# A change to a kernel

A Trainium2 kernel in Tile for eight cores. Each change is traced through the code before it is run; then its result is given, and at the end why.

## The inputs

From the reference program:

~~~python
D_MODEL = 1024
BATCH = 1
SEQ = 256
DEPTH = 2
CTX_LEN = 256
GRID_W = 64
N_MIXERS = 2
N_HEADS = 8
HEAD_DIM = 64
V_DIM = 2 * HEAD_DIM
QK_WIDTH = N_HEADS * 2 * HEAD_DIM
V_WIDTH = N_HEADS * V_DIM
ROPE_THETA = 10000.0
ROPE_PAIRS = HEAD_DIM // 4
N_FOURIER_GROUPS = 4
FOURIER_GROUP = D_MODEL // N_FOURIER_GROUPS
D_FF = 2816
N_MOD = 9
Q_BLOCK = 128
EPS = 1e-6
N_ATTN_LAYERS = (DEPTH + N_MIXERS - 1) // N_MIXERS
N_FOURIER_LAYERS = DEPTH // N_MIXERS
kernel_name = "hybrid_diffattn_fnet_macaron_dit_block"
_drawn_inputs = setup_float32
def setup_float32(seed: int = 0) -> dict:
    key = jax.random.key(0)
    ks = jax.random.split(key, 24)
    nrm = jax.random.normal
    f32 = jnp.float32
    NA, NF = N_ATTN_LAYERS, N_FOURIER_LAYERS
    return {
        "x": nrm(ks[0], (BATCH, SEQ, D_MODEL), f32),
        "c": nrm(ks[1], (BATCH, D_MODEL), f32),
        "ctx": nrm(ks[2], (BATCH, CTX_LEN, D_MODEL), f32),
        "c_ctx": nrm(ks[3], (D_MODEL,), f32),
        "norm_g": 1.0 + 0.05 * nrm(ks[4], (DEPTH, 3, D_MODEL), f32),
        "w_mod": 0.5 * nrm(ks[5], (DEPTH, D_MODEL, N_MOD * D_MODEL), f32) * D_MODEL ** -0.5,
        "b_mod": 0.01 * nrm(ks[6], (DEPTH, N_MOD * D_MODEL), f32),
        "ffn1_w_gu": nrm(ks[7], (DEPTH, D_MODEL, 2 * D_FF), f32) * D_MODEL ** -0.5,
        "ffn1_w_d": nrm(ks[8], (DEPTH, D_FF, D_MODEL), f32) * D_FF ** -0.5,
        "ffn2_w_gu": nrm(ks[9], (DEPTH, D_MODEL, 2 * D_FF), f32) * D_MODEL ** -0.5,
        "ffn2_w_d": nrm(ks[10], (DEPTH, D_FF, D_MODEL), f32) * D_FF ** -0.5,
        "attn_w_qkv": nrm(ks[11], (NA, D_MODEL, 2 * QK_WIDTH + V_WIDTH), f32) * D_MODEL ** -0.5,
        "attn_w_o": nrm(ks[12], (NA, V_WIDTH, D_MODEL), f32) * V_WIDTH ** -0.5,
        "attn_q_g": 1.0 + 0.05 * nrm(ks[13], (NA, HEAD_DIM), f32),
        "attn_k_g": 1.0 + 0.05 * nrm(ks[14], (NA, HEAD_DIM), f32),
        "attn_lam_q1": 0.1 * nrm(ks[15], (NA, HEAD_DIM), f32),
        "attn_lam_k1": 0.1 * nrm(ks[16], (NA, HEAD_DIM), f32),
        "attn_lam_q2": 0.1 * nrm(ks[17], (NA, HEAD_DIM), f32),
        "attn_lam_k2": 0.1 * nrm(ks[18], (NA, HEAD_DIM), f32),
        "attn_sub_g": 1.0 + 0.05 * nrm(ks[19], (NA, V_DIM), f32),
        "fourier_w": nrm(ks[20], (NF, D_MODEL, D_MODEL), f32) * D_MODEL ** -0.5,
    }
def setup_float32(seed=0):
    import zlib
    import numpy as np
    out = dict(_drawn_inputs(seed))
    spreads = {}
    factors = {'norm_g': 2.694,
     'b_mod': 3.318,
     'attn_q_g': 8.0,
     'attn_k_g': 8.0,
     'attn_lam_q1': 6.559,
     'attn_lam_k1': 8.0,
     'attn_lam_q2': 6.974,
     'attn_lam_k2': 8.0,
     'attn_sub_g': 4.837}
    for name, (base, spread) in spreads.items():
        noise = np.random.default_rng([zlib.crc32(name.encode()), seed]).standard_normal(out[name].shape)
        drawn = base * np.exp(spread * noise) if base else spread * noise
        out[name] = __import__('jax').numpy.asarray(drawn.astype(out[name].dtype))
    for name, factor in factors.items():
        out[name] = (out[name] * factor).astype(out[name].dtype)
    return out
def setup_inputs():
    return {k: jnp.asarray(v).astype(jnp.bfloat16) for k, v in setup_float32(0).items()}
~~~

## The kernel

This version passes the check below.

~~~python
import math
import numpy as np
import ml_dtypes
import concourse.bass as bass
from concourse import mybir
A8 = ("core_a", "core_b", "hbm")
ALU = mybir.AluOpType
AF = mybir.ActivationFunctionType
AX = mybir.AxisListType
F32, F16, BF, I32 = mybir.dt.float32, mybir.dt.float16, mybir.dt.bfloat16, mybir.dt.int32
GRP = [list(range(8))]
FF = 352
MT = ((0, 128), (128, 128), (256, 96))
def input_shard_spec():
    return {
        "c": (None, A8),
        "c_ctx": (A8,),
        "w_mod": (None, A8, None),
        "ffn1_w_d": (None, A8, None),
        "ffn2_w_d": (None, A8, None),
        "attn_w_o": (None, A8, None),
        "fourier_w": (None, None, A8),
    }
def _consts():
    n = np.arange(256)
    ang = 2 * np.pi * np.outer(n, n) / 256
    C = (np.cos(ang) / 16).reshape(2, 128, 256).transpose(1, 0, 2).reshape(128, 512)
    S = (np.sin(ang) / 16).reshape(2, 128, 256).transpose(1, 0, 2).reshape(128, 512)
    ident = np.eye(128)
    perm = np.zeros((128, 128))
    for p in range(128):
        perm[p ^ 16, p] = 1.0
    k16 = np.concatenate([ident, perm, C, S, -S], axis=1).astype(np.float16)
    blk = np.kron(np.eye(2), np.ones((64, 64))) / 64
    kbf = np.concatenate([ident, blk, np.full((128, 128), 1 / 1024), np.full((128, 128), 1 / 128)], axis=1)
    kbf = kbf.astype(ml_dtypes.bfloat16)
    rows = np.repeat(np.arange(4, dtype=np.float32), 64)
    cols = np.tile(np.arange(64, dtype=np.float32), 4)
    inv = (10000.0 ** (-(np.arange(16, dtype=np.float32) / 16))).astype(np.float32)
    a = np.concatenate([rows[:, None] * inv, cols[:, None] * inv], axis=-1).reshape(256, 2, 16)
    cos, sin = np.cos(a), np.sin(a)
    ct = np.zeros((128, 256), np.float32)
    st = np.zeros((128, 256), np.float32)
    for p in range(128):
        ax, hh, i = (p // 32) % 2, (p // 16) % 2, p % 16
        ct[p] = cos[:, ax, i]
        st[p] = sin[:, ax, i] * (-1.0 if hh == 0 else 1.0)
    kf = np.concatenate([ct, st], axis=1).astype(np.float32)
    return k16, kbf, kf
def kernel(tc, ins, outs):
    nc = tc.nc
    V, S, P, T, Y = nc.vector, nc.scalar, nc.gpsimd, nc.tensor, nc.sync
    ET = mybir.EngineType
    NOSYNC = mybir.DependencyInfo(mybir.DependencyClass.NoSync, mybir.DependencyReason.DATA)
    SYNC = mybir.DependencyInfo(mybir.DependencyClass.Sync, mybir.DependencyReason.DATA)
    c16, cbf, cf = _consts()
    d16, dbf, dfl = nc.inline_tensor(c16, name="k16"), nc.inline_tensor(cbf, name="kbf"), nc.inline_tensor(cf, name="kfl")
    pid = Y.partition_id()
    with tc.sbuf_pool(name="sb", bufs=1) as sb, tc.sbuf_pool(name="wk", bufs=2) as wk, tc.psum_pool(name="ps", bufs=1) as ps, tc.manual_schedule(engines={ET.PE, ET.Activation, ET.DVE, ET.SP, ET.Pool}):
        def bank(tag, bufs, dt=F32):
            return ps.tile([128, 512] if dt == F32 else [128, 1024], dt, tag=tag, bufs=bufs, name=tag)
        def gu_bank(dt=F32):
            return bank("gu", 3, dt)
        def dn_bank(dt=F32):
            return bank("dn", 3, dt)
        def sm_bank(dt=F32):
            return bank("sm", 2, dt)
        MW = {"m0": 32, "m1": 64, "m2": 24, "m3": 72}
        order = []
        loads = []
        paced = [False]
        def ld(out, in_, after=None):
            i = Y.dma_start(out=out, in_=in_)
            if paced[0]:
                tc.add_manual_dep(i.ins, loads[-2].ins.name, SYNC, reason="pace")
            if after is not None:
                tc.add_manual_dep(i.ins, after.ins.name, SYNC, reason="pace")
            loads.append(i)
            return i
        craw = sb.tile([128, 2], BF, name="craw")
        wm0 = sb.tile([128, 9216], BF, tag="wm", name="wm0")
        k16 = sb.tile([128, 1792], F16, name="k16s")
        kbf = sb.tile([128, 512], BF, name="kbfs")
        kfl = sb.tile([128, 512], F32, name="kfls")
        id16, perm16 = k16[:, 0:128], k16[:, 128:256]
        idbf, blk64, on1024, on128 = kbf[:, 0:128], kbf[:, 128:256], kbf[:, 256:384], kbf[:, 384:512]
        xt = [wk.tile([128, 1024], BF, tag="rv", bufs=4, name=f"xt{g}") for g in range(4)]
        xo = sb.tile([64, 1024], BF, name="xo")
        bm = sb.tile([72, 2, 128], BF, name="bm")
        ng = sb.tile([48, 128], BF, name="ng")
        tok = [ins["ctx"][0][0:128, :], ins["ctx"][0][128:256, :], ins["x"][0][0:128, :], ins["x"][0][128:256, :]]
        wgu, wd = {}, {}
        def ld_gu(l, f, parts=1):
            w = sb.tile([128, 8, 2, FF], BF, name=f"wgu{l}{f}")
            wgu[l, f] = w
            n = 8 // parts
            out = []
            for j in range(2):
                src = ins[f"ffn{f}_w_gu"][l][:, bass.ds(pid * FF + j * 2816, FF)].rearrange("(k p) f -> p k f", p=128)
                for q in range(parts):
                    out.append(lambda o=w[:, q * n:(q + 1) * n, j, :], s=src[:, q * n:(q + 1) * n, :], **kw: ld(o, s, **kw))
            return out
        def ld_d(l, f):
            w = sb.tile([128, 3, 1024], BF, name=f"wd{l}{f}")
            ld(w[:, 0:2, :], ins[f"ffn{f}_w_d"][l][0:256, :].rearrange("(k p) f -> p k f", p=128))
            ld(w[0:96, 2, :], ins[f"ffn{f}_w_d"][l][256:352, :])
            wd[l, f] = w
        S.dma_start(out=craw[:, 0:1], in_=ins["c"][0].rearrange("(p o) -> p o", o=1))
        S.dma_start(out=craw[:, 1:2], in_=ins["c_ctx"].rearrange("(p o) -> p o", o=1))
        ld(xt[0][:], tok[0])
        ld(k16[:, 0:256], d16[:, 0:256])
        ld(wm0[:, 0:2048], ins["w_mod"][0][:, 0:2048])
        ld(kbf[:], dbf[:, :])
        ld(ng[:], ins["norm_g"].rearrange("l j (a p) -> (l j a) p", p=128))
        ld(bm[:], ins["b_mod"].rearrange("l (b p) -> b l p", p=128))
        ld(xt[1][:], tok[1])
        gu01 = ld_gu(0, 1, 2)
        gu01[0]()
        eps = sb.tile([128, 1], F32, name="eps")
        V.memset(eps[:], 1e-6)
        mhalf = sb.tile([128, 1], F32, name="mhalf")
        V.memset(mhalf[:], -0.5)
        ones1 = sb.tile([1, 128], F32, name="ones1")
        V.memset(ones1[:], 1.0)
        wz = sb.tile([128, 128], F16, name="wz")
        V.memset(wz[:], 0.0)
        def warm(n, tile):
            for _ in range(n):
                T.matmul(tile[:, 0:128], lhsT=wz[:], rhs=wz[:], start=True, stop=True)
        def rsqrt(out, v, w, name):
            t = wk.tile([128, w], F32, tag=f"rs_t{w}", name=name + "t")
            u = wk.tile([128, w], F32, tag=f"rs_u{w}", name=name + "u")
            V.tensor_scalar(out.bitcast(I32), v.bitcast(I32), -0.5, float(0x5F1FFFF9), ALU.mult, ALU.add)
            yield
            V.tensor_tensor(t[:], out, out, ALU.mult)
            yield
            V.scalar_tensor_tensor(u[:], t[:], -0.703952253, v, ALU.mult, ALU.mult)
            yield
            V.scalar_tensor_tensor(out, u[:], 0.703952253 * 2.38924456, out, ALU.add, ALU.mult)
            yield
            V.tensor_tensor(t[:], out, out, ALU.mult)
            yield
            V.scalar_tensor_tensor(u[:], t[:], -0.5, v, ALU.mult, ALU.mult)
            yield
            V.scalar_tensor_tensor(out, u[:], 1.5, out, ALU.add, ALU.mult)
        def run(*gens):
            gens = list(gens)
            while gens:
                for g in list(gens):
                    if next(g, StopIteration) is StopIteration:
                        gens.remove(g)
        def late(g, n):
            for _ in range(n):
                yield
            yield from g
        opened = []
        def out_tile(kind):
            c = kind[0]
            if c == "p":
                return wk.tile([128, 8, 128], F16, tag="rv", bufs=4, name="rv")
            if c == "h":
                return wk.tile([128, 8, 8, 16], F16, tag="hall", bufs=4, name="hall")
            if c == "r":
                return wk.tile([128, 8, 16], F32, tag="rb", bufs=4, name="rb")
            if c == "m":
                return sb.tile([128, 8, MW[kind]], F32, name="mr" + kind)
            if c == "f":
                return sb.tile([128, 8, 2, 16], F16, name="fr")
            return wk.tile([128, 1024], BF, tag="xr", name="oall")
        def view(kind, t):
            if kind[0] == "h":
                return t[:].rearrange("p r a t -> p r (a t)")
            if kind[0] == "f":
                return t[:].rearrange("p a h t -> p a (h t)")
            return t[:]
        def open_next():
            if not order or opened:
                return
            kind = order.pop(0)
            t = out_tile(kind)
            o = view(kind, t)
            cm = tc.collective(replica_groups=GRP, shared_outs=[o], sems=1, stream=kind)
            opened.append((kind, t, o, cm, cm.__enter__()))
        def exchange(kind, in_):
            print("ORD", kind, flush=True)
            order.append(kind)
            open_next()
            k2, t, o, cm, cc = opened.pop()
            assert k2 == kind, (k2, kind)
            c = kind[0]
            pat = dict(rearrange="R p S f -> S p R f") if c in "pf" else dict(repeat="R p f -> S (R p) f" if c == "o" else "R p f -> S p R f")
            inc = cc.remote_dma_broadcast_einops(o, in_, remote_sem=cc.sems[0], **pat)
            cc.wait_inc(cc.sems[0], inc, acquire=[o])
            cm.__exit__(None, None, None)
            open_next()
            return t
        wms = [wm0]
        cs = sb.tile([128, 2], F16, name="cs")
        S.activation(cs[:], craw[:], AF.Silu)
        cop = {}
        def mods_partial(l, b0, b1, nv, name, stream):
            n = b1 - b0
            pm = sm_bank()
            for b in range(b0, b1):
                T.matmul(pm[:, (b - b0) * nv:(b - b0 + 1) * nv], lhsT=wms[l][:, b * 128:(b + 1) * 128], rhs=cs[:, 0:nv], start=True, stop=True)
            mine = sb.tile([128, n * nv], F32, name=name + "p")
            cop[name] = V.tensor_copy(mine[:], pm[:, 0:n * nv])
            return exchange(stream, mine[:])
        bt = sb.tile([128, 2, 72], F32, name="bt")
        gt = sb.tile([128, 2, 3, 8], F32, name="gt")
        md = {(0, 0): sb.tile([128, 9, 8], F32, name="md00"), (0, 1): sb.tile([128, 9, 8], F32, name="md01"), (1, 0): sb.tile([128, 9, 8], F32, name="md10")}
        md16 = {}
        coef = {}
        def mods_finish(l, every, b0, b1, nv):
            n = b1 - b0
            tot = sb.tile([128, n * nv], F32, name=f"mt{l}{b0}")
            V.tensor_reduce(tot[:], every[:].rearrange("p r f -> p f r"), AX.X, ALU.add)
            for v in reversed(range(nv)):
                V.tensor_tensor(md[l, v][:].rearrange("p k a -> p (k a)")[:, b0:b1], tot[:].rearrange("p (n v) -> p n v", v=nv)[:, :, v], bt[:, l, b0:b1], ALU.add)
        def mod_ab(l, v, j):
            a = sb.tile([128, 8], F32, name=f"ca{l}{v}{j}")
            V.scalar_tensor_tensor(a[:], md[l, v][:, 3 * j + 1, :], 1.0, gt[:, l, j, :], ALU.add, ALU.mult)
            coef[l, v, j] = (a, md[l, v][:, 3 * j, :])
        def mod_b16(l, j, vs):
            t = sb.tile([128, 8, len(vs)], F16, name=f"sh{l}{j}")
            for i, v in enumerate(vs):
                V.tensor_scalar(t[:, :, i], md[l, v][:, 3 * j, :], 16.0 if (l, j) == (1, 1) else 1.0, None, ALU.mult)
            md16[l, j] = t
        def mod_gate(l, v, j):
            if j == 1:
                coef[l, v, "g", j] = md[l, v][:, 5, :]
            else:
                g = sb.tile([128, 8], F32, name=f"cg{l}{v}{j}")
                V.tensor_scalar(g[:], md[l, v][:, 3 * j + 2, :], 8.0, None, ALU.mult)
                coef[l, v, "g", j] = g[:]
        ss = [sb.tile([128, 1], F32, name=f"ss{g}") for g in range(4)]
        r0 = [sb.tile([128, 1], F32, name=f"r0{g}") for g in range(4)]
        xT = {}
        def stat(g, eng):
            junk = wk.tile([128, 1024], F16, tag="junk", name="junk")
            if eng is S:
                S.activation(junk[:], xt[g][:], AF.Square, scale=1 / 32, accum_out=ss[g][:])
            else:
                V.scalar_tensor_tensor(junk[:], xt[g][:], 1 / 1024, xt[g][:], ALU.mult, ALU.mult, accum_out=ss[g][:])
            if g == 0:
                V.tensor_scalar(ss[g][:], ss[g][:], 1e-6, None, ALU.add)
                run(rsqrt(r0[g][:], ss[g][:], 1, "r0n"))
            else:
                P.tensor_scalar(ss[g][:], ss[g][:], 1e-6, None, ALU.add)
                P.tensor_tensor(r0[g][:], ss[g][:], mhalf[:], ALU.pow)
        def xnorm(g, split=False):
            xr = wk.tile([128, 1024], F16, tag="xr", name="xr")
            V.tensor_scalar(xr[:], xt[g][:], r0[g][:], None, ALU.mult)
            pxs = [dn_bank(F16), dn_bank(F16)] if split else [dn_bank(F16)] * 2
            for a in range(8):
                T.transpose(pxs[a // 4][:, a * 128:(a + 1) * 128], xr[:, a * 128:(a + 1) * 128], id16)
            xT[g] = pxs
        h0 = [wk.tile([128, 8, 8, 16], F16, tag="hall", bufs=4, name=f"h0{g}").rearrange("p r a t -> p (r a t)").rearrange("p (a q) -> p a q", a=8) for g in range(4)]
        def h0_evac(g, eng):
            a_, b_ = coef[0, 1 if g < 2 else 0, 0]
            for a in KO:
                src = xT[g][a // 4][:, a * 128:(a + 1) * 128]
                if eng is V or (eng is None and a < 4):
                    V.tensor_scalar(h0[g][:, a, :], src, a_[:, a:a + 1], b_[:, a:a + 1], ALU.mult, ALU.add)
                else:
                    S.activation(h0[g][:, a, :], src, AF.Identity, bias=b_[:, a:a + 1], scale=a_[:, a:a + 1])
        KO = (0, 4, 1, 5, 2, 6, 3, 7)
        wp = gu_bank()
        warm(30, wp)
        stat(0, V)
        m00 = mods_partial(0, 0, 16, 2, "m00", "m0")
        xnorm(0, True)
        pb = sm_bank(BF)
        T.transpose(pb[:, 144:192], ng[:], idbf[0:48, 0:48])
        for l in range(2):
            T.transpose(pb[:, l * 72:(l + 1) * 72], bm[:, l, :], idbf[0:72, 0:72])
        V.tensor_copy(gt[:].rearrange("p l j a -> p (l j a)"), pb[:, 144:192])
        V.tensor_copy(bt[:].rearrange("p l b -> p (l b)"), pb[:, 0:144])
        stat(1, S)
        gu01[1](after=cop["m00"])
        gu01[2]()
        gu01[3]()
        ld(xt[2][:], tok[2])
        ld(wm0[:, 2048:4096], ins["w_mod"][0][:, 2048:4096])
        ld(wm0[:, 4096:6144], ins["w_mod"][0][:, 4096:6144])
        ld(xt[3][:], tok[3])
        ld_d(0, 1)
        for g in range(4):
            ld(xo[g * 16:(g + 1) * 16, :], (ins["ctx"][0] if g < 2 else ins["x"][0])[bass.ds(pid * 16 + (g % 2) * 128, 16), :])
        wq = sb.tile([128, 8, 3, 128], BF, name="wq")
        def loads_2(after):
          for j in (1, 2, 0):
            ld(wq[:, :, j, :], ins["attn_w_qkv"][0][:, bass.ds(pid * 128 + j * 1024, 128)].rearrange("(k p) f -> p k f", p=128), after=after if j == 1 else None)
          for j_, nm in enumerate(("attn_q_g", "attn_k_g")):
            for hf in range(2):
                Y.dma_start(out=qkg[hf * 64:(hf + 1) * 64, j_:j_ + 1], in_=ins[nm][0].rearrange("(p o) -> p o", o=1))
          ld(kfl[:], dfl[:, :])
          ld(wm0[:, 6144:9216], ins["w_mod"][0][:, 6144:9216])
          Y.dma_start(out=sg[:], in_=ins["attn_sub_g"][0].rearrange("(p o) -> p o", o=1))
          for j_, nm in enumerate(("attn_lam_q1", "attn_lam_k1", "attn_lam_q2", "attn_lam_k2")):
            Y.dma_start(out=lamv[:, j_, :], in_=ins[nm][:, :])
          ld(wo[:], ins["attn_w_o"][0])
          paced[0] = True
        qkg = sb.tile([128, 2], BF, name="qkg")
        sg = sb.tile([128, 1], BF, name="sg")
        lamv = sb.tile([1, 4, 64], BF, name="lamv")
        wo = sb.tile([128, 1024], BF, name="wo")
        def late_loads(after):
            gu = ld_gu(0, 2, 2)
            gu[0](after=after)
            for i in gu[1:]:
                i()
            ld_d(0, 2)
            ld(k16[:, 256:1792], d16[:, 256:1792])
            ld(wf[:], ins["fourier_w"][0].rearrange("(g k p) f -> p g k f", g=4, p=128))
            wm1 = sb.tile([128, 9216], BF, tag="wm", name="wm1")
            wms.append(wm1)
            for j in range(6):
                ld(wm1[:, j * 1536:(j + 1) * 1536], ins["w_mod"][1][:, j * 1536:(j + 1) * 1536])
            for i in ld_gu(1, 1, 2):
                i()
            ld_d(1, 1)
            for i in ld_gu(1, 2, 2):
                i()
            ld_d(1, 2)
        wf = sb.tile([128, 4, 2, 128], BF, name="wf")
        warm(20, wp)
        mods_finish(0, m00, 0, 16, 2)
        mod_ab(0, 1, 0)
        h0_evac(0, None)
        xnorm(1)
        mod_ab(0, 0, 0)
        h0_evac(1, V)
        def gu_tile(act, mi, rhs, l, f, rb=None):
            m0, mw = MT[mi]
            pg = gu_bank()
            for j in range(2):
                for i, k in enumerate(KO):
                    T.matmul(pg[0:mw, j * 128:(j + 1) * 128], lhsT=wgu[l, f][:, k, j, m0:m0 + mw], rhs=rhs(k), start=(i == 0), stop=(i == 7))
            sl = wk.tile([128, 128], F32, tag="sl", bufs=3, name="sl")
            if rb is None:
                S.activation(sl[0:mw, :], pg[0:mw, 0:128], AF.Silu)
                V.scalar_tensor_tensor(act[0:mw, mi, :], pg[0:mw, 128:256], 0.0625, sl[0:mw, :], ALU.mult, ALU.mult)
            else:
                r, bg = rb
                gr = wk.tile([128, 2, 128], F32, tag="gr", bufs=3, name="gr")
                V.tensor_tensor(gr[0:mw, 0, :], pg[0:mw, 0:128], r[0:mw], ALU.mult)
                S.activation(sl[0:mw, :], gr[0:mw, 0, :], AF.Silu, bias=bg[0:mw, mi:mi + 1])
                V.scalar_tensor_tensor(gr[0:mw, 1, :], pg[0:mw, 128:256], 0.0625, r[0:mw], ALU.mult, ALU.mult)
                return lambda: V.scalar_tensor_tensor(act[0:mw, mi, :], gr[0:mw, 1, :], bg[0:mw, 3 + mi:4 + mi], sl[0:mw, :], ALU.add, ALU.mult)
        def ffn_gu(rhs, l, f, rb=None, between=()):
            act = wk.tile([128, 3, 128], F16, tag="act", bufs=3, name="act")
            between = list(between)
            pend = None
            for mi in range(3):
                p2 = gu_tile(act, mi, rhs, l, f, rb)
                if pend is not None:
                    pend()
                pend = p2
                if between:
                    b = between.pop(0)
                    if b is not None:
                        b()
            if pend is not None:
                pend()
            return act
        def ffn_bias(l, f, j):
            pm = sm_bank()
            for jj in range(2):
                for mi, (m0, mw) in enumerate(MT):
                    c = jj * 3 + mi
                    for k in range(8):
                        T.matmul(pm[0:mw, c:c + 1], lhsT=wgu[l, f][:, k, jj, m0:m0 + mw], rhs=md16[l, j][:, k, :], start=(k == 0), stop=(k == 7))
            t = sb.tile([128, 6], F32, name=f"gb{l}{f}")
            for c0, c1, mw in ((0, 2, 128), (2, 3, 96), (3, 5, 128), (5, 6, 96)):
                V.tensor_scalar(t[0:mw, c0:c1], pm[0:mw, c0:c1], 1.0 if c0 < 3 else 0.0625, None, ALU.mult)
            return t
        def down(act, w, kts, gate, stream, mid=None):
            part = wk.tile([128, 8, 8, 16], F16, tag="part", bufs=3, name="part")
            pds = [dn_bank(), dn_bank()]
            n = len(kts)
            early = [(h, i) for h in range(2) for i in range(n - 1)]
            for h, i in early + [(0, n - 1), (1, n - 1)]:
                mi, mw = kts[i]
                if i == n - 1 and h == 0 and mid is not None:
                    mid()
                for q in range(4):
                    T.matmul(pds[h][:, q * 128:(q + 1) * 128], lhsT=w(mi, mw, h * 4 + q), rhs=act(mi, mw), start=(i == 0 and q == 0), stop=(i == n - 1 and q == 3))
            for a in range(4):
                S.activation(part[:, :, a, :], pds[0][:, a * 128:(a + 1) * 128].rearrange("p (s t) -> p s t", s=8), AF.Identity, scale=gate[:, a:a + 1])
            V.tensor_tensor(part[:].rearrange("p s a t -> p a s t")[:, 4:8], pds[1][:].rearrange("p (a s t) -> p a s t", a=4, s=8), gate[:, 4:8, None, None].to_broadcast([128, 4, 8, 16]), ALU.mult)
            return exchange("p" + stream, part[:].rearrange("p s a t -> p s (a t)"))
        def ffn_down(act, l, f, gate, stream, mid=None):
            return down(lambda mi, mw: act[0:mw, mi, :], lambda mi, mw, a: wd[l, f][0:mw, mi, a * 128:(a + 1) * 128], [(i, m[1]) for i, m in enumerate(MT)], gate, stream, mid)
        def resid_sum(rv, xr):
            psu = sm_bank()
            for r in range(8):
                T.matmul(psu[:, 0:128], lhsT=id16, rhs=rv[:, r, :], start=(r == 0), stop=(r == 7))
            return V.tensor_tensor(xr[:].rearrange("p a t -> p (a t)"), xr[:].rearrange("p a t -> p (a t)"), psu[:, 0:128], ALU.add)
        def norm_send(xr, a_, stream):
            xa = wk.tile([128, 8, 16], F16, tag="xa", bufs=3, name="xa")
            V.tensor_tensor(xa[:], xr[:], a_[:, :, None].to_broadcast([128, 8, 16]), ALU.mult)
            sq = wk.tile([128, 8, 16], BF, tag="sq", bufs=3, name="sq")
            S.activation(sq[:], xr[:], AF.Square)
            h = exchange("h" + stream, xa[:].rearrange("p a t -> p (a t)"))
            return h, sq
        def norm_rms(sq, stream, out, lnexp):
            pm = sm_bank()
            for a in range(8):
                T.matmul(pm[:, 0:16], lhsT=on1024, rhs=sq[:, a, :], start=(a == 0), stop=(a == 7))
            rr = wk.tile([128, 16], F32, tag="rr", bufs=3, name="rr")
            if lnexp:
                S.activation(rr[:], pm[:, 0:16], AF.Ln, bias=eps[:])
                last["rr"] = S.activation(rr[:], rr[:], AF.Exp, scale=-0.5)
                rb = exchange("r" + stream, rr[:])
                out.append(rb[:].rearrange("p r t -> p (r t)"))
                return
            yield
            vv = wk.tile([128, 16], F32, tag="vv", bufs=3, name="vv")
            V.tensor_scalar(vv[:], pm[:, 0:16], 1e-6, None, ALU.add)
            yield from rsqrt(rr[:], vv[:], 16, "nr")
            rb = exchange("r" + stream, rr[:])
            out.append(rb[:].rearrange("p r t -> p (r t)"))
        st = ("0", "1")
        acts = [None] * 4
        hA, rA, sqs = [None] * 4, [None] * 4, [None] * 4
        def n1(g, j, l=0):
            v = 1 if g < 2 else 0
            resid_sum(rvs[g], xres[g])
            hA[g], sqs[g] = norm_send(xres[g], coef[l, v, j][0], st[g % 2])
        last = {}
        def n2g(g):
            o = []
            yield from norm_rms(sqs[g], st[g % 2], o, False)
            rA[g] = o[0]
        def n2(g, lnexp=False):
            o = []
            run(norm_rms(sqs[g], st[g % 2], o, lnexp))
            rA[g] = o[0]
        rvs = [None] * 4
        xres = []
        def own_rows():
            po = sm_bank(BF)
            for a in range(8):
                T.transpose(po[:, a * 64:(a + 1) * 64], xo[:, a * 128:(a + 1) * 128], idbf[0:64, 0:64])
            for g in range(4):
                t = sb.tile([128, 8, 16], F32, name=f"xres{g}")
                V.tensor_copy(t[:], po[:, 0:512].rearrange("p (a q) -> p a q", a=8)[:, :, g * 16:(g + 1) * 16])
                xres.append(t)
        mm = {}
        def m01_send():
            mm["01"] = mods_partial(0, 16, 48, 2, "m01", "m1")
        stat(2, S)
        acts[0] = ffn_gu(lambda k: h0[0][:, k, :], 0, 1)
        xnorm(2)
        acts[1] = ffn_gu(lambda k: h0[1][:, k, :], 0, 1, between=(lambda: (h0_evac(2, V), m01_send(), loads_2(cop["m01"])), lambda: stat(3, S), None))
        xnorm(3)
        acts[2] = ffn_gu(lambda k: h0[2][:, k, :], 0, 1, between=(lambda: h0_evac(3, S), None, own_rows))
        mods_finish(0, mm["01"], 16, 48, 2)
        for v in (1, 0):
            mod_gate(0, v, 0)
            mod_ab(0, v, 1)
        mod_gate(0, 0, 1)
        mod_b16(0, 1, (0, 1))
        rvs[0] = ffn_down(acts[0], 0, 1, coef[0, 1, "g", 0], st[0])
        acts[3] = ffn_gu(lambda k: h0[3][:, k, :], 0, 1)
        S.preload_act_table_set("natural_log_exp_and_others")
        rvs[1] = ffn_down(acts[1], 0, 1, coef[0, 1, "g", 0], st[1])
        n1(0, 1)
        gf = sb.tile([128, 2, 2], F32, name="gf")
        qkg16 = sb.tile([128, 2], F16, name="qkg16")
        V.tensor_copy(qkg16[:], qkg[:])
        pgx = sm_bank()
        T.matmul(pgx[:, 0:2], lhsT=id16, rhs=qkg16[:], start=True, stop=True)
        T.matmul(pgx[:, 2:4], lhsT=perm16, rhs=qkg16[:], start=True, stop=True)
        V.tensor_copy(gf[:].rearrange("p s j -> p (s j)"), pgx[:, 0:4])
        V.tensor_scalar(gf[:, :, 0], gf[:, :, 0], 0.125, None, ALU.mult)
        ctab = sb.tile([128, 2, 2, 256], F32, name="ctab")
        for s in range(2):
            for j in range(2):
                V.tensor_scalar(ctab[:, s, j, :], kfl[:, s * 256:(s + 1) * 256], gf[:, s, j:j + 1], None, ALU.mult)
        rvs[2] = ffn_down(acts[2], 0, 1, coef[0, 0, "g", 0], st[0], lambda: n2(0, True))
        n1(1, 1)
        rvs[3] = ffn_down(acts[3], 0, 1, coef[0, 0, "g", 0], st[1], lambda: n2(1, True))
        m02 = mods_partial(0, 48, 72, 1, "m02", "m2")
        gb = {}
        qb_ = sb.tile([128, 3, 2], F32, name="qkvb")
        pm = sm_bank()
        for j in range(3):
            for k in range(8):
                T.matmul(pm[:, j * 2:j * 2 + 2], lhsT=wq[:, k, j, :], rhs=md16[0, 1][:, k, :], start=(k == 0), stop=(k == 7))
        V.tensor_copy(qb_[:].rearrange("p j v -> p (j v)"), pm[:, 0:6])
        lp = sb.tile([1, 2, 64], F32, name="lp")
        V.tensor_tensor(lp[:], lamv[:, 0::2, :], lamv[:, 1::2, :], ALU.mult)
        ls = sb.tile([1, 2], F32, name="ls")
        V.tensor_reduce(ls[:], lp[:], AX.X, ALU.add)
        le = sb.tile([1, 2], F32, name="le")
        S.activation(le[:], ls[:], AF.Exp)
        nl = sb.tile([1, 1], F32, name="nl")
        V.scalar_tensor_tensor(nl[:], le[:, 1:2], -0.2, le[:, 0:1], ALU.add, ALU.subtract)
        sgs = sb.tile([128, 1], F32, name="sgs")
        V.tensor_scalar(sgs[:], sg[:], 0.8, None, ALU.mult)
        qk = sb.tile([128, 2, 256], F16, name="qk")
        kc = sb.tile([128, 256], F16, name="kc")
        vtok = sb.tile([128, 4, 128], F16, name="vtok")
        def proj(g):
            pk = dn_bank()
            js = (1, 2) if g < 2 else (0, 1, 2)
            for j in js:
                for k in range(8):
                    T.matmul(pk[:, j * 128:(j + 1) * 128], lhsT=wq[:, k, j, :], rhs=hA[g][:, :, k, :], start=(k == 0), stop=(k == 7))
            return pk
        def qkv(g, pk):
            v = 1 if g < 2 else 0
            n0 = 1 if g < 2 else 0
            nn = 2 - n0
            t0 = (g % 2) * 128
            W = nn * 128
            raw = wk.tile([128, 3, 128], F32, tag="raw", name="raw")
            V.tensor_tensor(raw[:, n0:3, :], pk[:, n0 * 128:384].rearrange("p (j t) -> p j t", t=128), rA[g][:, None, :].to_broadcast([128, 3 - n0, 128]), ALU.mult)
            yield
            r16 = wk.tile([128, 2, 128], F16, tag="r16", name="r16")
            sq = wk.tile([128, 2, 128], BF, tag="hsq", name="hsq")
            for j in range(n0, 2):
                S.activation(sq[:, j, :], raw[:, j, :], AF.Square, bias=qb_[:, j, v:v + 1])
            V.tensor_tensor(r16[:, n0:2, :], raw[:, n0:2, :], qb_[:, n0:2, v:v + 1].to_broadcast([128, nn, 128]), ALU.add)
            if g >= 2:
                psw = gu_bank()
                T.matmul(psw[:, 0:256], lhsT=perm16, rhs=r16[:].rearrange("p j t -> p (j t)"), start=True, stop=True)
            pm = sm_bank()
            T.matmul(pm[:, 0:W], lhsT=blk64, rhs=sq[:, n0:2, :].rearrange("p j t -> p (j t)"), start=True, stop=True)
            yield
            r = wk.tile([128, 2, 128], F32, tag="hr", name="hr")
            rf = r[:, n0:2, :].rearrange("p j t -> p (j t)")
            S.activation(rf, pm[:, 0:W], AF.Ln, bias=eps[:])
            S.activation(rf, rf, AF.Exp, scale=-0.5)
            if g >= 2:
                m1 = wk.tile([128, 2, 128], F32, tag="m1", name="m1")
                m2 = wk.tile([128, 2, 128], F32, tag="m2", name="m2")
                V.tensor_tensor(m1[:], r16[:], ctab[:, 0, :, t0:t0 + 128], ALU.mult)
                V.tensor_tensor(m2[:], psw[:, 0:256].rearrange("p (j t) -> p j t", j=2), ctab[:, 1, :, t0:t0 + 128], ALU.mult)
                V.tensor_tensor(m1[:], m1[:], m2[:], ALU.add)
                V.tensor_tensor(qk[:, :, t0:t0 + 128], m1[:], r[:], ALU.mult)
            else:
                V.scalar_tensor_tensor(kc[:, t0:t0 + 128], r16[:, 1, :], gf[:, 0, 1:2], r[:, 1, :], ALU.mult, ALU.mult)
            yield
            vT = wk.tile([128, 128], F16, tag="vT", name="vT")
            S.activation(vT[:], raw[:, 2, :], AF.Identity, bias=qb_[:, 2, v:v + 1])
            pv = sm_bank(F16)
            T.transpose(pv[:, 0:128], vT[:], id16)
            S.copy(vtok[:, g, :], pv[:, 0:128])
        n1(2, 1)
        pks = [proj(0)]
        n2(2, True)
        n1(3, 1)
        pks.append(proj(1))
        n2(3, True)
        late_loads(last["rr"])
        pks.append(proj(2))
        run(qkv(0, pks[0]), late(qkv(1, pks[1]), 1))
        pks.append(proj(3))
        run(qkv(2, pks[2]), late(qkv(3, pks[3]), 1))
        pnl = sm_bank()
        T.matmul(pnl[:, 0:1], lhsT=ones1[:], rhs=nl[:], start=True, stop=True)
        nlam = sb.tile([128, 1], F32, name="nlam")
        V.tensor_copy(nlam[:], pnl[:, 0:1])
        es, rz = {}, {}
        def scores(qb, c):
            pS = gu_bank()
            q_ = qk[c * 64:(c + 1) * 64, 0, qb * 128:(qb + 1) * 128]
            T.matmul(pS[:, 0:256], lhsT=q_, rhs=kc[c * 64:(c + 1) * 64, :], start=True, stop=True)
            T.matmul(pS[:, 256:512], lhsT=q_, rhs=qk[c * 64:(c + 1) * 64, 1, :], start=True, stop=True)
            nm = wk.tile([128, 1], F32, tag="nm", bufs=4, name="nm")
            V.tensor_reduce(nm[:], pS[:], AX.X, ALU.max, negate=True)
            yield
            e = wk.tile([128, 512], F16, tag="e", bufs=4, name="e")
            z = wk.tile([128, 1], F32, tag="z", bufs=4, name="z")
            S.activation(e[:], pS[:], AF.Exp, bias=nm[:], accum_out=z[:])
            yield
            r = wk.tile([128, 1], F32, tag="rz", bufs=4, name="rz")
            V.reciprocal(r[:], z[:])
            if c == 1:
                V.tensor_tensor(r[:], r[:], nlam[:], ALU.mult)
                V.tensor_scalar(e[:], e[:], r[:], None, ALU.mult)
            es[qb, c], rz[qb, c] = e, r
        on = {}
        def attend(qb):
            am = wk.tile([128, 512], F16, tag="am", name="am")
            V.scalar_tensor_tensor(am[:], es[qb, 0][:], rz[qb, 0][:], es[qb, 1][:], ALU.mult, ALU.add)
            yield
            pT = sm_bank(F16)
            for kb in range(4):
                T.transpose(pT[:, kb * 128:(kb + 1) * 128], am[:, kb * 128:(kb + 1) * 128], id16)
            aT = wk.tile([128, 512], F16, tag="aT", name="aT")
            if qb == 0:
                S.copy(aT[:], pT[:, 0:512])
            else:
                V.tensor_copy(aT[:], pT[:, 0:512])
            yield
            pO = dn_bank()
            for kb in range(4):
                T.matmul(pO[:, 0:128], lhsT=vtok[:, kb, :], rhs=aT[:, kb * 128:(kb + 1) * 128], start=(kb == 0), stop=(kb == 3))
            osq = wk.tile([128, 128], BF, tag="osq", name="osq")
            S.activation(osq[:], pO[:, 0:128], AF.Square)
            yield
            pm = sm_bank()
            T.matmul(pm[:, 0:128], lhsT=on128, rhs=osq[:], start=True, stop=True)
            ro = wk.tile([128, 128], F32, tag="ro", name="ro")
            S.activation(ro[:], pm[:, 0:128], AF.Ln, bias=eps[:])
            S.activation(ro[:], ro[:], AF.Exp, scale=-0.5)
            yield
            t = wk.tile([128, 128], F16, tag="on", name="on")
            V.scalar_tensor_tensor(t[:], pO[:, 0:128], sgs[:], ro[:], ALU.mult, ALU.mult)
            on[qb] = t
            rvs[2 + qb] = down(lambda mi, mw: on[qb][:], lambda mi, mw, a: wo[:, a * 128:(a + 1) * 128], [(0, 128)], coef[0, 0, "g", 1], st[qb])
        def both(a, b, c):
            run(a, b)
            yield
            yield from c
        run(scores(0, 0), late(scores(0, 1), 0), late(scores(1, 0), 1), late(scores(1, 1), 1))
        run(attend(0), attend(1))
        mods_finish(0, m02, 48, 72, 1)
        mod_ab(0, 0, 2)
        mod_gate(0, 0, 2)
        mod_b16(0, 2, (0,))
        gb[0, 2] = ffn_bias(0, 2, 2)
        S.preload_act_table(AF.Silu)
        def ffn_layer(l, f, gate, bias, nxt, pre=(None, None, None), post=(), mid=()):
            h2 = hA[2]
            a0 = ffn_gu(lambda k: h2[:, :, k, :], l, f, (rA[2], bias), between=pre[:3])
            g3 = n2g(3) if pre[0] is None and pre[2] is not None else None
            rvs[2] = ffn_down(a0, l, f, gate, st[0], (lambda: next(g3)) if g3 else None)
            if g3:
                run(g3)
            h3, r3 = hA[3], rA[3]
            if nxt is not None:
                bt_ = (None, lambda: n1(2, nxt[1], nxt[0]), lambda: n2(2))
            else:
                bt_ = (None, None, lambda: final(0))
            a1 = ffn_gu(lambda k: h3[:, :, k, :], l, f, (r3, bias), between=bt_)
            for m in post:
                m()
            rvs[3] = ffn_down(a1, l, f, gate, st[1])
            for m in mid:
                m()
        def final(i):
            resid_sum(rvs[2 + i], xres[2 + i])
            xb = wk.tile([128, 8, 16], BF, tag="xb", name="xb")
            V.tensor_copy(xb[:], xres[2 + i][:])
            pt = sm_bank(BF)
            for a in range(8):
                T.transpose(pt[0:16, a * 128:(a + 1) * 128], xb[:, a, :], idbf)
            ot = wk.tile([16, 1024], BF, tag="junk", name="ot")
            V.tensor_copy(ot[:], pt[0:16, :])
            oall = exchange("o" + st[i], ot[:])
            Y.dma_start(out=outs[0][0][i * 128:(i + 1) * 128, :], in_=oall[:])
        pq = sb.tile([128, 8, 2, 128], F16, name="pq")
        def fold(s):
            for mt in range(2):
                pp = dn_bank()
                for kt in range(2):
                    o = 256 + s * 512 + kt * 256 + mt * 128
                    T.matmul(pp[:].rearrange("p (g f) -> p g f", g=4), lhsT=k16[:, o:o + 128], rhs=wf[:, :, kt, :], start=(kt == 0), stop=(kt == 1))
                if mt == 0:
                    V.tensor_copy(pq[:, mt::2, s, :], pp[:].rearrange("p (g f) -> p g f", g=4))
                else:
                    S.copy(pq[:, mt::2, s, :], pp[:].rearrange("p (g f) -> p g f", g=4))
        fold(0)
        n1(2, 2)
        fold(1)
        n1(3, 2)
        n2(2)
        m1 = mods_partial(1, 0, 72, 1, "m1", "m3")
        def mods1_fin():
            mods_finish(1, m1, 0, 72, 1)
            for j in range(3):
                mod_ab(1, 0, j)
                mod_gate(1, 0, j)
                mod_b16(1, j, (0,))
        def bias(l, f, j):
            def go():
                gb[l, f] = ffn_bias(l, f, j)
            return go
        ffn_layer(0, 2, coef[0, 0, "g", 2], gb[0, 2], (1, 0), pre=(lambda: n2(3), None, mods1_fin), post=(bias(1, 1, 0),))
        ffn_layer(1, 1, coef[1, 0, "g", 0], gb[1, 1], (1, 1), pre=(None, None, lambda: n1(3, 0, 1)))
        pf = dn_bank()
        for i in range(2):
            g = 2 + i
            if i == 1:
                n1(3, 1, 1)
                g3 = n2g(3)
                run(g3)
            hc = wk.tile([128, 8, 128], F16, tag="hc", name="hc")
            hv = hA[g][:].rearrange("p r a t -> p a r t")
            V.tensor_copy(hc[:, 0:4, :].rearrange("p a (r t) -> p a r t", r=8), hv[:, 0:4])
            S.copy(hc[:, 4:8, :].rearrange("p a (r t) -> p a r t", r=8), hv[:, 4:8])
            ph = dn_bank()
            for n_, k in enumerate(KO):
                T.matmul(ph[:, 0:256], lhsT=hc[:, k, :], rhs=pq[:, k, :, :].rearrange("p s f -> p (s f)"), start=(n_ == 0), stop=(n_ == 7))
            prt = sm_bank()
            T.matmul(prt[:, 0:1], lhsT=rA[g][0:1, :], rhs=ones1[0:1, 0:1], start=True, stop=True)
            rt = wk.tile([128, 1], F32, tag="rt", name="rt")
            V.tensor_copy(rt[:], prt[:, 0:1])
            t = wk.tile([128, 256], F16, tag="hp", name="hp")
            V.tensor_scalar(t[:], ph[:, 0:256], rt[:], None, ALU.mult)
            for s in range(2):
                o = 256 + (0 if s == 0 else 1024) + i * 256
                T.matmul(pf[:, 0:256], lhsT=t[:, s * 128:(s + 1) * 128], rhs=k16[:, o:o + 256], start=(i == 0 and s == 0), stop=(i == 1 and s == 1))
            if i == 0:
                for k in range(8):
                    T.matmul(pf[:, 0:1], lhsT=pq[:, k, 0, :], rhs=md16[1, 1][:, k, :], start=False, stop=False)
        fo = sb.tile([128, 8, 2, 16], F16, name="fo")
        V.tensor_copy(fo[:].rearrange("p s h t -> p h s t"), pf[:, 0:256].rearrange("p (h s t) -> p h s t", h=2, s=8))
        fr = exchange("f", fo[:].rearrange("p s h t -> p s (h t)"))
        gb[1, 2] = ffn_bias(1, 2, 2)
        tmp = wk.tile([128, 8, 2, 16], F32, tag="ftmp", name="ftmp")
        V.tensor_tensor(tmp[:], fr[:], coef[1, 0, "g", 1][:, :, None, None].to_broadcast([128, 8, 2, 16]), ALU.mult)
        for i in range(2):
            g = 2 + i
            V.tensor_tensor(xres[g][:], xres[g][:], tmp[:, :, i, :], ALU.add)
            hA[g], sqs[g] = norm_send(xres[g], coef[1, 0, 2][0], st[i])
        n2(2)
        n2(3)
        ffn_layer(1, 2, coef[1, 0, "g", 2], gb[1, 2], None)
        final(1)
~~~

## The check

Each version is built for the chip and then run in the instruction-level simulator with its race detector on. The run must end, and the outputs must be finite and agree with the reference within bounds. A version can fail by a data race, a semaphore race, a deadlock, NaN or inf, wrong values, a read of memory that it has not written, or a refusal by the build. The simulator fills memory that was never written with NaN and refuses most reads of bytes that still belong to an earlier tile. Tile gives a tile its slot at its first write; tiles of one tag take their slots in the order in which the code first writes them, while other ready work may be reordered; a deadlock over slots is found when the kernel is built. The race detector takes semaphore waits and drains, with what follows from them, as order. Queue order serves between TensorE's matmuls and transposes, except in the row-tile case below; on another engine it does not order a compute instruction's write after an earlier compute instruction's read, whatever the distance. It also counts as data races, when nothing orders them, two engines on one PSUM bank and 32-partition quadrant, reads included; two matmuls from different row tiles of one tiling mode into one bank and quadrant; and two Pool instructions in which different Q7 cores both read or both write the same 16 partitions, the cores being counted from each operand's start partition. A wait on an engine's compute instruction covers its earlier compute instructions. Most reads of SBUF or PSUM bytes last written under another tensor's name are refused, padding included.

## Change 1, to the kernel above

~~~diff
--- before.py
+++ after.py
@@ -120,6 +120,8 @@
         V.memset(eps[:], 1e-6)
         mhalf = sb.tile([128, 1], F32, name="mhalf")
         V.memset(mhalf[:], -0.5)
+        ones16 = sb.tile([16, 128], F32, name="ones16")
+        V.memset(ones16[:], 1.0)
         ones1 = sb.tile([1, 128], F32, name="ones1")
         V.memset(ones1[:], 1.0)
         wz = sb.tile([128, 128], F16, name="wz")
@@ -160,6 +162,8 @@
                 return wk.tile([128, 8, 128], F16, tag="rv", bufs=4, name="rv")
             if c == "h":
                 return wk.tile([128, 8, 8, 16], F16, tag="hall", bufs=4, name="hall")
+            if c == "c":
+                return wk.tile([128, 8, 160], F16, tag="hctx", name="hctx")
             if c == "r":
                 return wk.tile([128, 8, 16], F32, tag="rb", bufs=4, name="rb")
             if c == "m":
@@ -344,9 +348,9 @@
             else:
                 r, bg = rb
                 gr = wk.tile([128, 2, 128], F32, tag="gr", bufs=3, name="gr")
-                V.tensor_tensor(gr[0:mw, 0, :], pg[0:mw, 0:128], r[0:mw], ALU.mult)
+                V.tensor_tensor(gr[0:mw, 0, :].rearrange("p (r t) -> p r t", r=8), pg[0:mw, 0:128].rearrange("p (r t) -> p r t", r=8), r[0:mw], ALU.mult)
                 S.activation(sl[0:mw, :], gr[0:mw, 0, :], AF.Silu, bias=bg[0:mw, mi:mi + 1])
-                V.scalar_tensor_tensor(gr[0:mw, 1, :], pg[0:mw, 128:256], 0.0625, r[0:mw], ALU.mult, ALU.mult)
+                V.scalar_tensor_tensor(gr[0:mw, 1, :].rearrange("p (r t) -> p r t", r=8), pg[0:mw, 128:256].rearrange("p (r t) -> p r t", r=8), 0.0625, r[0:mw], ALU.mult, ALU.mult)
                 return lambda: V.scalar_tensor_tensor(act[0:mw, mi, :], gr[0:mw, 1, :], bg[0:mw, 3 + mi:4 + mi], sl[0:mw, :], ALU.add, ALU.mult)
         def ffn_gu(rhs, l, f, rb=None, between=()):
             act = wk.tile([128, 3, 128], F16, tag="act", bufs=3, name="act")
@@ -406,6 +410,22 @@
             return h, sq
         def norm_rms(sq, stream, out, lnexp):
             pm = sm_bank()
+            if not lnexp:
+                for a in range(8):
+                    T.matmul(pm[0:16, 0:1], lhsT=sq[:, a, :], rhs=on1024[:, 0:1], start=(a == 0), stop=(a == 7))
+                yield
+                v1 = wk.tile([16, 1], F32, tag="v1", name="v1")
+                V.tensor_scalar(v1[:], pm[0:16, 0:1], 1e-6, None, ALU.add)
+                P.tensor_tensor(v1[:], v1[:], mhalf[0:16, :], ALU.pow)
+                yield
+                dg = wk.tile([16, 16], F32, tag="dg", name="dg")
+                V.tensor_scalar(dg[:], id16[0:16, 0:16], v1[:], None, ALU.mult)
+                T.matmul(pm[:, 16:32], lhsT=ones16[:], rhs=dg[:], start=True, stop=True)
+                rr = wk.tile([128, 16], F32, tag="rr", bufs=3, name="rr")
+                V.tensor_copy(rr[:], pm[:, 16:32])
+                rb = exchange("r" + stream, rr[:])
+                out.append(rb)
+                return
             for a in range(8):
                 T.matmul(pm[:, 0:16], lhsT=on1024, rhs=sq[:, a, :], start=(a == 0), stop=(a == 7))
             rr = wk.tile([128, 16], F32, tag="rr", bufs=3, name="rr")
@@ -413,26 +433,37 @@
                 S.activation(rr[:], pm[:, 0:16], AF.Ln, bias=eps[:])
                 last["rr"] = S.activation(rr[:], rr[:], AF.Exp, scale=-0.5)
                 rb = exchange("r" + stream, rr[:])
-                out.append(rb[:].rearrange("p r t -> p (r t)"))
-                return
-            yield
-            vv = wk.tile([128, 16], F32, tag="vv", bufs=3, name="vv")
-            V.tensor_scalar(vv[:], pm[:, 0:16], 1e-6, None, ALU.add)
-            yield from rsqrt(rr[:], vv[:], 16, "nr")
-            rb = exchange("r" + stream, rr[:])
-            out.append(rb[:].rearrange("p r t -> p (r t)"))
+                out.append(rb)
         st = ("0", "1")
         acts = [None] * 4
         hA, rA, sqs = [None] * 4, [None] * 4, [None] * 4
         def n1(g, j, l=0):
             v = 1 if g < 2 else 0
             resid_sum(rvs[g], xres[g])
+            if v == 1:
+                a_ = coef[l, v, j][0]
+                xc = wk.tile([128, 160], F16, tag="xc", name="xc")
+                V.tensor_tensor(xc[:, 0:128].rearrange("p (a t) -> p a t", a=8), xres[g][:], a_[:, :, None].to_broadcast([128, 8, 16]), ALU.mult)
+                sq = wk.tile([128, 8, 16], BF, tag="sq", bufs=3, name="sq")
+                S.activation(sq[:], xres[g][:], AF.Square)
+                hA[g], sqs[g] = xc, sq
+                return
             hA[g], sqs[g] = norm_send(xres[g], coef[l, v, j][0], st[g % 2])
         last = {}
         def n2g(g):
             o = []
             yield from norm_rms(sqs[g], st[g % 2], o, False)
             rA[g] = o[0]
+        def n2c(g):
+            pm = sm_bank()
+            for a in range(8):
+                T.matmul(pm[:, 0:16], lhsT=on1024, rhs=sqs[g][:, a, :], start=(a == 0), stop=(a == 7))
+            rr = hA[g][:, 128:160].bitcast(F32)
+            S.activation(rr, pm[:, 0:16], AF.Ln, bias=eps[:])
+            S.activation(rr, rr, AF.Exp, scale=-0.5)
+            t = exchange("c" + st[g % 2], hA[g][:])
+            hA[g] = t[:, :, 0:128].rearrange("p r (a t) -> p r a t", a=8)
+            rA[g] = t[:, :, 128:160].bitcast(F32)
         def n2(g, lnexp=False):
             o = []
             run(norm_rms(sqs[g], st[g % 2], o, lnexp))
@@ -479,10 +510,9 @@
         for s in range(2):
             for j in range(2):
                 V.tensor_scalar(ctab[:, s, j, :], kfl[:, s * 256:(s + 1) * 256], gf[:, s, j:j + 1], None, ALU.mult)
-        rvs[2] = ffn_down(acts[2], 0, 1, coef[0, 0, "g", 0], st[0], lambda: n2(0, True))
+        rvs[2] = ffn_down(acts[2], 0, 1, coef[0, 0, "g", 0], st[0], lambda: n2c(0))
         n1(1, 1)
-        rvs[3] = ffn_down(acts[3], 0, 1, coef[0, 0, "g", 0], st[1], lambda: n2(1, True))
-        m02 = mods_partial(0, 48, 72, 1, "m02", "m2")
+        rvs[3] = ffn_down(acts[3], 0, 1, coef[0, 0, "g", 0], st[1], lambda: n2c(1))
         gb = {}
         qb_ = sb.tile([128, 3, 2], F32, name="qkvb")
         pm = sm_bank()
@@ -517,7 +547,7 @@
             t0 = (g % 2) * 128
             W = nn * 128
             raw = wk.tile([128, 3, 128], F32, tag="raw", name="raw")
-            V.tensor_tensor(raw[:, n0:3, :], pk[:, n0 * 128:384].rearrange("p (j t) -> p j t", t=128), rA[g][:, None, :].to_broadcast([128, 3 - n0, 128]), ALU.mult)
+            V.tensor_tensor(raw[:, n0:3, :].rearrange("p j (r t) -> p j r t", r=8), pk[:, n0 * 128:384].rearrange("p (j r t) -> p j r t", r=8, t=16), rA[g][:, None, :, :].to_broadcast([128, 3 - n0, 8, 16]), ALU.mult)
             yield
             r16 = wk.tile([128, 2, 128], F16, tag="r16", name="r16")
             sq = wk.tile([128, 2, 128], BF, tag="hsq", name="hsq")
@@ -555,6 +585,7 @@
         n1(3, 1)
         pks.append(proj(1))
         n2(3, True)
+        m02 = mods_partial(0, 48, 72, 1, "m02", "m2")
         late_loads(last["rr"])
         pks.append(proj(2))
         run(qkv(0, pks[0]), late(qkv(1, pks[1]), 1))
@@ -625,23 +656,25 @@
         mod_b16(0, 2, (0,))
         gb[0, 2] = ffn_bias(0, 2, 2)
         S.preload_act_table(AF.Silu)
-        def ffn_layer(l, f, gate, bias, nxt, pre=(None, None, None), post=(), mid=()):
+        def ffn_layer(l, f, gate, bias, nxt, pre=(None, None, None), g3=None, btw=None, post=()):
             h2 = hA[2]
-            a0 = ffn_gu(lambda k: h2[:, :, k, :], l, f, (rA[2], bias), between=pre[:3])
-            g3 = n2g(3) if pre[0] is None and pre[2] is not None else None
+            a0 = ffn_gu(lambda k: h2[:, :, k, :], l, f, (rA[2], bias), between=pre)
+            if g3 is not None:
+                g3 = n2g(3)
             rvs[2] = ffn_down(a0, l, f, gate, st[0], (lambda: next(g3)) if g3 else None)
             if g3:
                 run(g3)
             h3, r3 = hA[3], rA[3]
             if nxt is not None:
-                bt_ = (None, lambda: n1(2, nxt[1], nxt[0]), lambda: n2(2))
+                bt_ = (btw, lambda: n1(2, nxt[1], nxt[0]), None)
             else:
                 bt_ = (None, None, lambda: final(0))
             a1 = ffn_gu(lambda k: h3[:, :, k, :], l, f, (r3, bias), between=bt_)
+            g2 = n2g(2) if nxt is not None else None
+            rvs[3] = ffn_down(a1, l, f, gate, st[1], (lambda: (next(g2), next(g2))) if g2 else None)
+            if g2:
+                run(g2)
             for m in post:
-                m()
-            rvs[3] = ffn_down(a1, l, f, gate, st[1])
-            for m in mid:
                 m()
         def final(i):
             resid_sum(rvs[2 + i], xres[2 + i])
@@ -681,8 +714,8 @@
             def go():
                 gb[l, f] = ffn_bias(l, f, j)
             return go
-        ffn_layer(0, 2, coef[0, 0, "g", 2], gb[0, 2], (1, 0), pre=(lambda: n2(3), None, mods1_fin), post=(bias(1, 1, 0),))
-        ffn_layer(1, 1, coef[1, 0, "g", 0], gb[1, 1], (1, 1), pre=(None, None, lambda: n1(3, 0, 1)))
+        ffn_layer(0, 2, coef[0, 0, "g", 2], gb[0, 2], (1, 0), pre=(lambda: n2(3), None, None), btw=mods1_fin, post=(bias(1, 1, 0),))
+        ffn_layer(1, 1, coef[1, 0, "g", 0], gb[1, 1], (1, 1), pre=(None, None, lambda: n1(3, 0, 1)), g3=True)
         pf = dn_bank()
         for i in range(2):
             g = 2 + i
@@ -698,7 +731,7 @@
             for n_, k in enumerate(KO):
                 T.matmul(ph[:, 0:256], lhsT=hc[:, k, :], rhs=pq[:, k, :, :].rearrange("p s f -> p (s f)"), start=(n_ == 0), stop=(n_ == 7))
             prt = sm_bank()
-            T.matmul(prt[:, 0:1], lhsT=rA[g][0:1, :], rhs=ones1[0:1, 0:1], start=True, stop=True)
+            T.matmul(prt[:, 0:1], lhsT=rA[g][0:1].rearrange("p r t -> p (r t)"), rhs=ones1[0:1, 0:1], start=True, stop=True)
             rt = wk.tile([128, 1], F32, tag="rt", name="rt")
             V.tensor_copy(rt[:], prt[:, 0:1])
             t = wk.tile([128, 256], F16, tag="hp", name="hp")
~~~

### Trace

1. The hunks in order.
- `ones16` is a new [16,128] F32 tile in `sb`.
- `out_tile` gets kind "c": [128,8,160] F16, tag `hctx`, two slots.
- `gu_tile` reads `r[0:mw]` as [mw,8,16].
- `norm_rms` without `lnexp` uses a [16,1] sum, a Pool `pow`, a diagonal `dg`, and a second matmul into the same `sm` tile.
- The exchanged `rb` is now returned unflattened.
- `n1` for groups 0 and 1 fills `xc` and sends nothing. `n2c` adds the rms and sends both as "c0"/"c1".
- The "m2" exchange moves after `n2(3, True)`.
- `qkv` uses a 4-D broadcast of `rA`.
- `ffn_layer` takes `g3` and `btw`, and runs `n2g(2)` around the second `down`.
- The `prt` matmul flattens `rA`.

2. Values of the new rms.
`T.matmul(pm[0:16, 0:1], lhsT=sq[:, a, :], rhs=on1024[:, 0:1], ...)` contracts 128 partitions, with M=16 and N=1. Eight trips over `a` sum 1024 squares, each times 1/1024, so row t holds the mean square of token t. V adds 1e-6, and Pool raises to `mhalf[0:16, :]`, which `V.memset(mhalf[:], -0.5)` wrote. `dg` is the 16×16 identity scaled per row. With `ones16` as lhsT (K=16, M=128), every output partition holds r[t] in column t, the layout that the old path sent.

3. PSUM in that path.
Does the second matmul, with `start=True`, harm the first group? It clears bits over the bank, not data (the Trainium skill's PSUM page). The first group is complete, and column 0 was already read into `v1`. The chain V read, Pool, V `dg`, PE orders the bank accesses. The final V copy follows the matmul by data. Pool touches only the SBUF tiles `v1` and `mhalf`, both from partition 0. Legal and ordered.

4. Generators.
For (0,2), `g3=None` and pre[0] runs `n2(3)`, so `r3` is set before it is read. For (1,1), `g3=True` becomes `n2g(3)`. pre[2] has run `n1(3, 0, 1)` by then, and `mid` calls `next(g3)` once. `g2` is advanced twice in the second `down`: the first takes it through the eight matmuls, the second through the `pow`. `run(g2)` then builds `dg` and exchanges "r0". `rA[2]` is therefore set before the next layer evaluates `(rA[2], bias)`, and before the Fourier loop. For (1,2), `nxt` is None and `g2` is None.

5. Is `coef[1,0,0]` made in time?
`btw=mods1_fin` runs at position 0 of `a1`, and `n1(2, 0, 1)` at position 1. `post` bias(1,1,0) comes later still and finds `md16[1, 0]`. Order holds.

6. Slots.
Tag `sm` has two. While `g2` holds its `pm`, the second `down` asks only for `dn` banks and its exchange takes none, so no third `sm` tile is requested. `xc` and `hctx` have two tiles for two slots. `v1` and `dg` are released by their readers, and `rb` now has fewer users. No cycle forms. Engine order agrees too: the `pow` precedes, in program order, the exchange that needs it.

7. The packed context message.
`xc` columns 0:128 come from V. Columns 128:160 are 64 bytes from byte 256, viewed as 16 F32 values and written by S Ln and then Exp. All 160 F16 columns are written before `exchange` reads `hA[g][:]`. The destination [128,8,160] is filled by "R p f -> S p R f". `hA[g]` then has shape [128,8,8,16] with row step 160, so `proj` reads `[:, :, k, :]` as 8×16 with step 160. `rA` is [128,8,16] F32 with step 80, its address a multiple of 4. The `qkv` product has three free dimensions, as does the passing gate multiply in `down`.

8. Do F32 bits sent as F16 raise a NaN complaint?
The low halfword of an F32 rms can have the F16 pattern of NaN or inf. Only the transfer handles these bytes as F16: `proj` stops at column 128, and arithmetic uses the F32 view. A copy that moves bytes keeps them. The Trainium skill does not say how a checker treats such a copy, so this stays a possibility.

9. Moved "m2".
`mods_partial(0, 48, 72, ...)` still stands before `late_loads`, which first writes `wm1` over the `wm` slot, so `wm0` is read under its own name. `last["rr"]` comes from `n2(2, True)` and `n2(3, True)`, both earlier. `mods_finish(0, m02, ...)` is far later.

10. Space, rounded to 32 bytes.
Pool `sb` before the change: `wm` 18432, `wgu` 45056, `wd` 24576, `wq` 6144, received mods 6144, `pq` 4096, `ctab` 4096, `k16s` 3584; `kfls`, `xo`, `wo`, `wf` and `xres` 2048 each; the rest about 11712. Total 134080.
Pool `wk` without the dropped tags: `rv` 8192, `hall` 8192, `part` 6144; `xr`, `junk`, `e` and `hc` 4096 each; `gr` and `raw` 3072 each; the rest 26624. Total 71680.
The old `vv`, `rs_t16` and `rs_u16` (448 bytes) go. New: `ones16` 512, `hctx` 5120, `xc` 640, `v1` 64, `dg` 128, together 6464. The sum is 212224. The Trainium skill's SBUF page gives about 208 KiB usable, about 212800 bytes. It fits by about 600 bytes, a margin that unseen constants could consume.

11. Remaining operands.
`gr`, `pg` and `r` all become [mw,8,16], so shapes agree. `rA[g][0:1]` flattens to [1,128], as `prt` needs. `ones16` and `dg` are both F32, as are the operands of the passing `pnl` matmul.

12. Forecast.
No ordering or value fault follows from the printed lines. The riskiest new access is the mixed F16/F32 `xc` message, closed by the S writes through `rr = hA[g][:, 128:160].bitcast(F32)` before `exchange("c" + st[g % 2], hA[g][:])`. Doubt remains over the margin of about 600 bytes and over NaN-looking halfwords. A pass is the likelier result.

Verdict before the run: it passes the check (chance of passing: 66 in 100).

### Result

The version produced NaN or inf.

~~~text
concourse.bass_interp.WorkerFailure: Worker process crashed during simulation: 4 (exit code 1), 6 (exit code 1), 7 (exit code 1)
Worker 4 raised bass_rust.NonfiniteError: xc_789 has 128 nan elements, 0.625%
(The other workers' errors are in this exception's `raised`, and on stderr.)
~~~

## Trying a fix

Step 8 left this open. `xc_789` is `xc`, 128 × 160 halfwords; 128 NaN elements are 0.625% of them: likely one token's F32 rms halfword, equal on all partitions. Declaring both ends F32 cures it, since finite F16 pairs never form an F32 NaN.

~~~diff
--- before.py
+++ after.py
@@ -164,5 +164,5 @@
                 return wk.tile([128, 8, 8, 16], F16, tag="hall", bufs=4, name="hall")
             if c == "c":
-                return wk.tile([128, 8, 160], F16, tag="hctx", name="hctx")
+                return wk.tile([128, 8, 80], F32, tag="hctx", name="hctx")
             if c == "r":
                 return wk.tile([128, 8, 16], F32, tag="rb", bufs=4, name="rb")
@@ -443,6 +443,6 @@
             if v == 1:
                 a_ = coef[l, v, j][0]
-                xc = wk.tile([128, 160], F16, tag="xc", name="xc")
-                V.tensor_tensor(xc[:, 0:128].rearrange("p (a t) -> p a t", a=8), xres[g][:], a_[:, :, None].to_broadcast([128, 8, 16]), ALU.mult)
+                xc = wk.tile([128, 80], F32, tag="xc", name="xc")
+                V.tensor_tensor(xc[:, 0:64].bitcast(F16).rearrange("p (a t) -> p a t", a=8), xres[g][:], a_[:, :, None].to_broadcast([128, 8, 16]), ALU.mult)
                 sq = wk.tile([128, 8, 16], BF, tag="sq", bufs=3, name="sq")
                 S.activation(sq[:], xres[g][:], AF.Square)
@@ -459,10 +459,10 @@
             for a in range(8):
                 T.matmul(pm[:, 0:16], lhsT=on1024, rhs=sqs[g][:, a, :], start=(a == 0), stop=(a == 7))
-            rr = hA[g][:, 128:160].bitcast(F32)
+            rr = hA[g][:, 64:80]
             S.activation(rr, pm[:, 0:16], AF.Ln, bias=eps[:])
             S.activation(rr, rr, AF.Exp, scale=-0.5)
             t = exchange("c" + st[g % 2], hA[g][:])
-            hA[g] = t[:, :, 0:128].rearrange("p r (a t) -> p r a t", a=8)
-            rA[g] = t[:, :, 128:160].bitcast(F32)
+            hA[g] = t[:, :, 0:64].bitcast(F16).rearrange("p r (a t) -> p r a t", a=8)
+            rA[g] = t[:, :, 64:80]
         def n2(g, lnexp=False):
             o = []
~~~

A finite F16 high half is at most 0x7BFF in magnitude, so its F32 exponent stays below all ones, and the rms columns are true F32 values. The message keeps 320 bytes and both tiles their space. New risk: `bitcast` from F32 down to F16 on a sliced view, which the kernel has not used; the widening form already built. A second fault hidden later in the run is possible, so a pass is likely but not sure. Chance of passing: 80 in 100.

The patched version passed the check.

The run confirms that the build accepts the narrowing `bitcast` and that the outputs hold; the patched version was not run on a chip. Retyping `xc` and `hctx` only quiets the check: the same 320 bytes per partition are sent and read with the same values. It gives up no overlap and no part of the change. Apart from the lines of `xc` and `hctx`, no printed line packs another dtype into an exchanged tile. No run tested the `xc` and `hctx` hunks apart.

## Why change 1 failed

The message counts NaN elements in `xc`: halves of F32 rms values whose bits are an F16 NaN. The same bytes typed as F32 pass. The message names no dtype. In the failing version the tile and the exchange's view of it were both F16, so the runs do not tell which of the two the check goes by; the patch makes both F32. Before the change the F16 `xa` and the F32 `rr` went out in exchanges of their own dtypes.

On a chip only the checker objects: the transfer moves bytes between equal dtypes, and the values are used as F32.

The trace in hindsight. Step 8 asked the right question and left it at "this stays a possibility" without counting the patterns. The check names NaN or inf as a failure, and `exchange` reads all 160 F16 columns of `xc`. Of the 65536 patterns of a low half, 2046 are an F16 NaN, 3.1% if the low halves are roughly uniform. Two context groups on eight cores send 2 × 8 × 16 = 256 values, so about eight hits are expected. If the check reads the message as F16, failure was near certain, and 66 in 100 was far too high.

Step 12 then called this access "closed" by the S writes before the exchange. Those writes prove that the bytes are written, not that they are finite as F16. The deciding steps that hold are 7, on the layout of the message, and 10, whose sum of 212224 bytes adds up; the run got past the build.

To carry over. When a change packs F32 values into a narrower-typed tile and sends the whole tile, count how many bit patterns read as NaN or inf under the dtype in which the tile is declared and sent, times the values sent. Wide typing is safe for packed finite F16 pairs.
